# A change to a kernel

A Trainium2 kernel in raw Bass. Each change is traced through the code before it is run; then its result is given, and at the end why.

## The inputs

From the reference program:

~~~python
D_MODEL = 2048
BATCH = 1
SEQ = 256
DEPTH = 1
ATTN_HEADS = 8
ATTN_HEAD_DIM = 128
ATTN_WIDTH = ATTN_HEADS * ATTN_HEAD_DIM
DILATED_PATTERNS = ((128, 1), (512, 4), (2048, 16))
Q_BLOCK = 128
ROPE_THETA = 500000.0
ROT_DIM = ATTN_HEAD_DIM // 4
HGRN_HEADS = 8
HGRN_EXPAND = 128
HGRN_HEAD_V = 128
HGRN_KEY_WIDTH = HGRN_HEADS * HGRN_EXPAND
HGRN_VAL_WIDTH = HGRN_HEADS * HGRN_HEAD_V
HGRN_CHUNK = 64
MIX_WIDTH = ATTN_WIDTH + HGRN_VAL_WIDTH
IN_WIDTH = 3 * ATTN_WIDTH + 2 * HGRN_KEY_WIDTH + 2 * HGRN_VAL_WIDTH
D_FF = 5632
CONV_WIDTH = 3
N_MOD = 6
EPS = 1e-6
kernel_name = "hybrid_dilated_swa_hgrn2_convffn_adaln"
_drawn_inputs = setup_inputs
def setup_inputs(seed: int = 0) -> dict:
    key = jax.random.key(seed)
    ks = jax.random.split(key, 16)
    f32 = jnp.float32
    nrm = lambda k, shape, s: jax.random.normal(k, shape, f32) * s
    x = jax.random.normal(ks[0], (BATCH, SEQ, D_MODEL), f32)
    c = jax.random.normal(ks[1], (BATCH, D_MODEL), f32)
    offset = jax.random.randint(ks[2], (BATCH, 1), 0, 1024, dtype=jnp.int32)
    positions = offset + jnp.arange(SEQ, dtype=jnp.int32)[None, :]
    return {
        "x": x,
        "c": c,
        "positions": positions,
        "w_ada": nrm(ks[3], (DEPTH, D_MODEL, N_MOD * D_MODEL), 0.5 * D_MODEL ** -0.5),
        "b_ada": nrm(ks[4], (DEPTH, N_MOD * D_MODEL), 0.01),
        "norm1_w": 1.0 + nrm(ks[5], (DEPTH, D_MODEL), 0.02),
        "w_in": nrm(ks[6], (DEPTH, D_MODEL, IN_WIDTH), D_MODEL ** -0.5),
        "lb_logits": nrm(ks[7], (DEPTH + 1, HGRN_KEY_WIDTH), 0.5),
        "gnorm_w": 1.0 + nrm(ks[8], (DEPTH, HGRN_HEAD_V), 0.02),
        "w_out": nrm(ks[9], (DEPTH, MIX_WIDTH, D_MODEL), MIX_WIDTH ** -0.5),
        "norm2_w": 1.0 + nrm(ks[10], (DEPTH, D_MODEL), 0.02),
        "w_up": nrm(ks[11], (DEPTH, D_MODEL, 2 * D_FF), D_MODEL ** -0.5),
        "conv_w": nrm(ks[12], (DEPTH, CONV_WIDTH, 2 * D_FF), CONV_WIDTH ** -0.5),
        "conv_b": nrm(ks[13], (DEPTH, 2 * D_FF), 0.01),
        "w_down": nrm(ks[14], (DEPTH, D_FF, D_MODEL), D_FF ** -0.5),
        "final_norm_w": 1.0 + nrm(ks[15], (D_MODEL,), 0.02),
    }
def setup_inputs(seed=0):
    import zlib
    import numpy as np
    out = dict(_drawn_inputs(seed))
    spreads = {}
    factors = {'b_ada': 5.189,
     'norm1_w': 8.0,
     'lb_logits': 7.013,
     'gnorm_w': 8.0,
     'norm2_w': 8.0,
     'conv_b': 39.506,
     'final_norm_w': 7.547}
    for name, (base, spread) in spreads.items():
        noise = np.random.default_rng([zlib.crc32(name.encode()), seed]).standard_normal(out[name].shape)
        drawn = base * np.exp(spread * noise) if base else spread * noise
        out[name] = __import__('jax').numpy.asarray(drawn.astype(out[name].dtype))
    for name, factor in factors.items():
        out[name] = (out[name] * factor).astype(out[name].dtype)
    return out
~~~

## The kernel

This version passes the check below. Parts that the changes do not touch are left out, as marked.

~~~python
from contextlib import ExitStack
import numpy as np
import concourse.bass as bass
from concourse import mybir
F32 = mybir.dt.float32
F32R = mybir.dt.float32r
U8 = mybir.dt.uint8
I32 = mybir.dt.int32
ALU = mybir.AluOpType
ACT = mybir.ActivationFunctionType
AX = mybir.AxisListType
P = 128
SEQ, D, FF = 256, 2048, 5632
KT = D // P
TB = SEQ // P
HEADS, DH = 8, 128
ROT = DH // 4
LEVELS = 8
NF = FF // P
EPS = 1e-6
SCALE = DH ** -0.5
UW = 512
UK = 2
RING = 4
AHEAD = 3
AW = D // 2
HQ, HF, HG, AQ, AK = 0, 8, 16, 24, 32
SH1, SC1, G1, SH2, SC2, G2 = range(6)
class Phase:
    def __init__(self, kind, groups, units, ada, last):
        self.kind, self.groups, self.units, self.ada = kind, groups, units, ada
        self.tiles = 4 if kind == "channel" else 2
        self.unit0, self.tile0, self.pe0, self.ada0, self.chan0 = last
        self.pe_per = units - 1 + self.tiles
# ... lines 35 to 37 left out
                self.ada0 + n * self.ada, self.chan0 + n * self.tiles * (self.kind == "channel"))
def phases():
    at, out = (0, 0, 1, 2 * KT, 0), {}
    for name, kind, groups, units, ada in (
            ("hq_hf", "channel", 4, 8, 8), ("hi", "token", 2, 8, 8), ("hg", "channel", 2, 8, 8),
            ("aq_ak", "channel", 4, 8, 8), ("av", "token", 2, 8, 0), ("out", "token", 4, 8, 0),
            ("up", "channel", 22, 8, 0), ("down", "token", 4, 22, 0)):
        out[name] = Phase(kind, groups, units, ada, at)
        at = out[name].next()
        if name == "up":
            out["up"].ada_pairs = 8
            at = at[:3] + (at[3] + 32,) + at[4:]
# ... lines 50 to 57 stand in the diff
    def do(self, ins):
        ins.then_inc(self.sem, 1)
        self.n += 1
    def wait(self):
        self.eng.wait_ge(self.sem, self.base + self.n)
    def then(self, ins):
        self.do(ins)
        self.wait()
    def enter(self, i, per):
        self.start, self.per, self.base, self.n = self.n, per, self.n + i * per, 0
    def leave(self, times):
        assert self.n == self.per, (self.n, self.per)
        self.base, self.n = 0, self.start + times * self.per
# ... lines 71 to 75 left out
    neg = np.where(m > 0, 0, -1e30).astype(np.float32)
    rot = np.zeros((P, P), np.float32)
# ... lines 78 to 86 left out
def build(nc, x, c, positions, w_ada, b_ada, norm1_w, w_in, lb_logits, gnorm_w, w_out,
          norm2_w, w_up, conv_w, conv_b, w_down, final_norm_w, tab_f32, tab_lv, out):
    PH = phases()
# ... lines 90 to 93 left out
    with ExitStack() as ctx:
        names = {}
        def at(off, name, shape, dt=F32):
            return nc.alloc_sbuf_tensor_at(name, [P] + shape, dt, offset=BASE + off)
        def sem(name):
            names[name] = ctx.enter_context(nc.semaphore(name))
            return names[name]
        BASE = 16512
        K = 1024
# ... lines 103 to 111 left out
        Z = 96 * K
        proj = at(Z, "proj", [40, SEQ])
# ... lines 114 to 116 left out
        x1 = at(Z, "x1", [TB, D])
        g1b = at(Z + 16 * K, "g1b", [D])
        xn = at(Z + 24 * K, "xn", [TB, D])
        vtok = at(Z + 40 * K, "vtok", [TB, 2 * HEADS * DH])
# ... lines 121 to 125 left out
        ytmp = at(Z + 66 * K, "ytmp", [UW])
        tot = at(Z + 72 * K, "tot", [SEQ])
        aT = at(Z + 73 * K, "aT", [3, P])
        hv = at(Z + 75 * K, "hv", [TB, DH])
        osq = at(Z + 76 * K, "osq", [SEQ])
        orstd = at(Z + 77 * K, "orstd", [SEQ])
        onorm = at(Z + 78 * K, "onorm", [SEQ])
# ... lines 133 to 139 stand in the diff
        sinr = at(Z + 88 * K, "sinr", [SEQ])
        rtmp = at(Z + 89 * K, "rtmp", [2, SEQ])
        acc = at(Z + 91 * K, "acc", [D])
        tab = at(Z + 99 * K, "tab", [7 * P + 1])
        lvm = at(Z + 103 * K, "lvm", [LEVELS, P], U8)
# ... lines 145 to 150 left out
        Q = Z + 104 * K
        ident = at(Q, "ident", [P])
        ones = at(Q + 512, "ones", [P])
        evt = at(Z + 111 * K + 864 - 4 * K, "evt", [4, SEQ])
# ... lines 155 to 158 left out
        rot, neg, mult, freq = tab[:, 0:P], tab[:, P:4 * P], tab[:, 4 * P:7 * P], tab[:, 7 * P:7 * P + 1]
        n1w, n2w, lbl = prm[:, 16:32], prm[:, 32:48], prm[:, 48:64]
        gn = prm[:, 64:65]
        cw, cb = prm[:, 65:65 + 264], prm[:, 65 + 264:65 + 352]
        csilu = small[:, 0:16]
        A1, B1, A2, B2 = (small[:, 16 + 16 * j:32 + 16 * j] for j in range(4))
# ... lines 165 to 167 left out
        mx, den = small[:, 124:126], small[:, 126:128]
        rden = small[:, 128:130]
        epsc, scratch = small[:, 130:131], small[:, 131:132]
        bank = ctx.enter_context(nc.psum_tensor("bank", [P, 8, 512], F32))
        ps = [bank[:, b, :] for b in range(8)]
        s_in = sem("s_in")
        s_inc = sem("s_inc")
        s_cst = sem("s_cst")
        s_lvm = sem("s_lvm")
# ... lines 177 to 183 left out
        s_ada = sem("s_ada")
        s_pe = sem("s_pe")
# ... lines 186 to 192 stand in the diff
        s_s = sem("s_s")
        s_p = sem("s_p")
# ... lines 195 to 207 left out
        s_h = sem("s_h")
        s_ang = sem("s_ang")
        s_cs = sem("s_cs")
        s_gates = sem("s_gates")
        s_f = sem("s_f")
# ... lines 213 to 218 stand in the diff
        s_lvC = sem("s_lvC")
        s_scA = sem("s_scA")
# ... lines 221 to 223 left out
        s_aT = sem("s_aT")
        s_cross = sem("s_cross")
        s_crossC = sem("s_crossC")
        s_oT = sem("s_oT")
# ... lines 228 to 233 stand in the diff
        s_smask = sem("s_smask")
        s_smax = sem("s_smax")
        s_prob = sem("s_prob")
        s_pn = sem("s_pn")
        s_pT = sem("s_pT")
        s_pTc = sem("s_pTc")
        s_ao = sem("s_ao")
        s_aoc = sem("s_aoc")
        s_mixhi = sem("s_mixhi")
        s_mix = sem("s_mix")
# ... lines 244 to 302 left out
        def _(gp):
# ... lines 304 to 332 stand in the diff
            gp.wait_ge(s_mix, 2)
            gp.dma_start(x1[:], x_tok).then_inc(s_xre, 16)
            gp.wait_ge(s_h, 2 * KT)
            gp.dma_start(x1_dram, x1[:]).then_inc(s_spill, 16)
            init_acc(acc_g2, G2)
            gp.wait_ge(s_spill, 16)
            gp.wait_ge(s_pe, PH["down"].pe0)
            gp.dma_start(xr[:], x1_dram).then_inc(s_xr, 16)
            gp.dma_start(fnb[:], final_norm_w.rearrange("(o d) -> o d", o=1).to_broadcast([P, D])).then_inc(s_xr, 16)
# ... lines 342 to 348 stand in the diff
                        norm2_w.rearrange("o (r p) -> (o r) p", p=P), lb_logits.rearrange("o (r p) -> (o r) p", p=P),
# ... lines 350 to 355 left out
            def hi_part(slot, count, ready=None):
                act.wait_ge(s_w[slot], count)
                if ready is not None:
                    act.wait_ge(s_pe, ready)
# ... lines 360 to 379 stand in the diff
            act.activation(lbe, lbe, ACT.Exp).then_inc(s_lbe, 1)
            def norm_sums(src, scratch, n):
                for b in range(TB):
# ... lines 383 to 409 left out
            stream("av")
            act.wait_ge(s_evac, PH["aq_ak"].tile0 + 4)
            act.activation(proj[:, HQ:HQ + 8, :], proj[:, HQ:HQ + 8, :], ACT.Silu).then_inc(s_gates, 1)
# ... lines 413 to 437 stand in the diff
            act.wait_ge(s_ms, 1)
            norm_sums(x1, junk, 1)
            h_hi(1)
            ph = PH["up"]
            def ffn_half(i, half, finished):
                pe0 = (i * 2 + half) * ph.pe_per + ph.pe0
# ... lines 444 to 479 left out
        def _(pe):
# ... lines 481 to 503 left out
            def mod_columns(a, col, k0=0, k1=KT, bank0=7):
                for k in range(k0, k1):
                    last = pe.matmul(ps[bank0][:, col + k:col + k + 1], a[:, k * P:(k + 1) * P], ones[:, 0:1],
                                     start=True, stop=True)
                last.then_inc(s_red, 1)
            def channel_group(ph, i, h_done, bank0=0, reuse=4, between=None):
                for j in range(ph.units):
                    slot = (ph.unit0 + j) % RING
                    pe.wait_ge(s_lo, i * ph.units + (ph.unit0 + j + 1 + 4))
# ... lines 513 to 519 stand in the diff
                            kk = j * UK + k
                            pe.matmul(out, whi[:, slot, k, cols], h[:, kk].rearrange("p a t -> p (a t)"),
                                      start=(kk == 0), stop=False, skip_group_check=True)
                            last = pe.matmul(out[:, 0:SEQ], wlo[:, slot, k, cols], h[:, kk, 0, :],
                                             start=False, stop=(kk == KT - 1), skip_group_check=True)
                        if j == ph.units - 1:
                            last.then_inc(s_pe, 1)
                    if j < ph.units - 1:
# ... lines 528 to 539 stand in the diff
                        for k in range(UK):
                            kk = j * UK + k
                            first, end = kk == 0, kk == ph.units * UK - 1
                            pe.matmul(ps[bank0 + b], hi(kk, b), whi[:, slot, k, :], start=first, stop=False)
                            pe.matmul(ps[bank0 + b], hi(kk, b), wlo[:, slot, k, :], start=False, stop=False)
                            last = pe.matmul(ps[bank0 + b], lo(kk, b), whi[:, slot, k, :], start=False, stop=end)
                        if j == ph.units - 1:
                            last.then_inc(s_pe, 1)
                    if j < ph.units - 1:
                        last.then_inc(s_pe, 1)
# ... lines 550 to 554 left out
            pe.wait_ge(s_xTc, KT // 2)
            pe.wait_ge(s_prm, 2)
            def first_columns(q):
                mod_columns(acc, 0, 4 * q, 4 * q + 4, 4 + q)
# ... lines 559 to 586 stand in the diff
                    for l in range(3):
                        last = pe.matmul(ps[4 + b][:, (l + 1) * P:(l + 2) * P], ks[:, l, tok], qp[:, l, tok],
                                         start=True, stop=True)
                last.then_inc(s_scA, 1)
                pe.wait_ge(s_lvB, hd + 1)
                for b in range(TB):
                    tok = slice(b * P, (b + 1) * P)
                    for l in range(3, 7):
                        last = pe.matmul(ps[6 + b][:, (l - 3) * P:(l - 2) * P], ks[:, l, tok], qp[:, l, tok],
                                         start=True, stop=True)
                last.then_inc(s_scB, 1)
                pe.wait_ge(s_lvC, hd + 1)
                pe.wait_ge(s_mA, hd + 1)
                pe.matmul(ps[4][:, 0:P], ks[:, 7, 0:P], qp[:, 7, P:SEQ], start=True, stop=True).then_inc(s_cross, 1)
# ... lines 601 to 645 stand in the diff
                for half in range(2):
                    pe_group = Group(ph, half)
                    channel_group(pe_group, i * 2, KT, 4 * half, 8)
            pe.wait_ge(s_ada, PH["down"].ada0 + 4)
            pe.wait_ge(s_evac, PH["down"].tile0 - 4 + 4)
            mod_row(acc_g2, (0, 1, 2, 3))
# ... lines 652 to 665 stand in the diff
            dve.sem_inc(s_ada, RING)
            dve.sem_inc(s_evac, 4)
# ... lines 668 to 685 left out
            def ada(a, number, slot, count, row):
                dve.wait_ge(s_a[slot], count)
                dve.scalar_tensor_tensor(out=a[:], in0=araw[:, slot], scalar=csilu[:, bass.ds(row, 1)], in1=a[:],
                                         op0=ALU.mult, op1=ALU.add).then_inc(s_ada, 1)
# ... lines 690 to 698 left out
            def ada(a, mine, slot, count, row, half):
                dve.wait_ge(s_a[slot], count)
                dve.wait_ge(s_ada, mine)
                cols = slice(half * AW, (half + 1) * AW)
                dve.scalar_tensor_tensor(out=a[:, cols], in0=araw[:, slot], scalar=csilu[:, bass.ds(row, 1)],
                                         in1=a[:, cols], op0=ALU.mult, op1=ALU.add).then_inc(s_ada, 1)
# ... lines 705 to 724 left out
            def first_columns(q):
                cols = slice(4 * q, 4 * q + 4)
                dve.wait_ge(s_red, 2 * q + 2)
                st.do(dve.tensor_copy(B1[:, cols], ps[4 + q][:, 4 * q:4 * q + 4]))
                dve.scalar_tensor_tensor(out=A1[:, cols], in0=ps[4 + q][:, KT + 4 * q:KT + 4 * q + 4], scalar=1.0,
                                         in1=n1w[:, cols], op0=ALU.add, op1=ALU.mult).then_inc(s_redc, 1)
                dve.wait_ge(s_redc, q + 1)
                st.wait()
# ... lines 733 to 751 left out
            dve.wait_ge(s_xTc, KT // 2)
            h_tiles(0, lambda k: xT[:, k, :], A1, B1)
            def lo_part(unit, slot, ready):
                dve.wait_ge(s_hi, unit)
# ... lines 756 to 796 stand in the diff
            st.then(dve.tensor_tensor(fv, fv, one_lb.unsqueeze(2).to_broadcast([P, 8, SEQ]), ALU.mult))
            st.then(dve.tensor_tensor(fv, fv, lb.unsqueeze(2).to_broadcast([P, 8, SEQ]), ALU.add))
# ... lines 799 to 810 stand in the diff
                lv_sems = {3: s_lvA, 7: s_lvB}
                off = 0
                for l in range(LEVELS - 1):
# ... lines 814 to 828 left out
                    ins = dve.tensor_tensor(kn[:, :, 0], kl[:, :, 0], second.to_broadcast([P, n, w]), ALU.mult)
# ... lines 830 to 833 left out
                    elif l == 5:
                        ins.then_inc(s_lvB, 1)
                        dve.wait_ge(s_lvB, hd + 1)
                        st.wait()
                    elif l == 6:
# ... lines 839 to 844 stand in the diff
                    for part, freed in ((0, s_mA), (1, s_mB)):
                        lv = slice(4 * part, 4 * part + 4)
                        ins = dve.tensor_tensor(msk[:, lv, :], ps[4 + 2 * part + b][:, :].rearrange("p (l t) -> p l t", l=4),
# ... lines 848 to 855 left out
                    else:
                        st.wait()
                    ins = dve.tensor_reduce(aT[:, 2 * b, :], msk[:].rearrange("p l t -> p t l"), AX.X, ALU.add)
                    if b:
# ... lines 860 to 896 stand in the diff
                dve.tensor_scalar(prob[:, 0:P], prob[:, 0:P], rden[:, 0:1], None, ALU.mult).then_inc(s_pn0, 1)
                dve.tensor_scalar(prob[:, P:], prob[:, P:], rden[:, 1:2], None, ALU.mult).then_inc(s_pn, 1)
# ... lines 899 to 904 stand in the diff
            dve.wait_ge(s_red, 11)
            for q in range(4):
                ins = dve.tensor_copy(g1b[:, q * UW:(q + 1) * UW], ps[4 + q][:, :])
# ... lines 908 to 937 stand in the diff
                dst = up if half else gate
                def w(tap, f):
                    return cw[:, bass.ds(i * 4 + (half * NF + tap * 88 + f), 1)]
# ... lines 941 to 953 left out
                elif step == 3:
                    st.wait()
                    for f in range(4):
                        ins = dve.scalar_tensor_tensor(out=dst[:, f, 2:], in0=evt[:, f, :SEQ - 2], scalar=w(0, f),
# ... lines 958 to 997 left out
            for g in range(ph_down.groups):
                pe0 = ph_down.pe0 + g * ph_down.pe_per
                for j in range(AHEAD, ph_down.units + AHEAD):
# ... lines 1001 to 1005 left out
                    if g == 0 and AHEAD + 9 <= j < AHEAD + 13:
# ... lines 1007 to 1009 left out
                        if q < 3:
                            st.do(ins)
                        else:
# ... lines 1013 to 1019 stand in the diff
                    st.wait()
                    dve.tensor_tensor(junk2[:, 0:UW], ps[(4, 6, 0, 2)[g] + b], g2b[:, cols], ALU.mult).then_inc(s_evac, 1)
                    dve.wait_ge(s_evac, ph_down.tile0 + g * 2 + b + 1 + 4)
# ... lines 1023 to 1047 left out
~~~

## The check

Each version is built for the chip and then run in the instruction-level simulator with its race detector on. The run must end, and the outputs must be finite and agree with the reference within bounds. A version can fail by a data race, a semaphore race, a deadlock, NaN or inf, wrong values, a read of memory that it has not written, or a refusal by the build. The simulator fills memory that was never written with NaN and refuses most reads of bytes that still belong to an earlier tile.

## Change 1, to the kernel above

~~~diff
--- before.py
+++ after.py
@@ -50,8 +50,10 @@
     return out
 class Group:
     def __init__(self, ph, n):
-        self.units = ph.units
+        self.kind, self.units, self.tiles, self.pe_per, self.ada = ph.kind, ph.units, ph.tiles, ph.pe_per, ph.ada
         self.unit0, self.tile0 = ph.unit0 + n * ph.units, ph.tile0 + n * ph.tiles
+        self.pe0, self.ada0, self.chan0 = ph.pe0 + n * ph.pe_per, ph.ada0 + n * ph.ada, ph.chan0 + n * ph.tiles
+        self.bank0 = self.tile0 % 8
 class Steps:
     def __init__(self, eng, sem):
         self.eng, self.sem, self.n, self.base = eng, sem, 0, 0
@@ -133,7 +135,10 @@
         aq = at(Z + 79 * K, "aq", [SEQ])
         avh = at(Z + 80 * K, "avh", [TB, DH])
         smask = at(Z + 81 * K, "smask", [3 * P])
-        msk = at(Z + 81 * K, "msk", [LEVELS, P])
+        lvl = at(Z + 81 * K, "lvl", [LEVELS, P])
+        acc_c = at(Z + 72 * K, "acc_c", [D])
+        msk = at(64 * K, "msk", [LEVELS, P])
+        rtmp8 = at(68 * K, "rtmp8", [8, SEQ])
         prob = at(Z + 83 * K, "prob", [3 * P])
         probT = at(Z + 85 * K, "probT", [3 * P])
         cosr = at(Z + 87 * K, "cosr", [SEQ])
@@ -186,7 +191,7 @@
         s_evt = sem("s_evt")
         s_evac = sem("s_evac")
         s_acc = sem("s_acc")
-        s_accz = sem("s_accz")
+        s_acc_c = sem("s_acc_c")
         s_red = sem("s_red")
         s_redc = sem("s_redc")
         s_v = sem("s_v")
@@ -213,6 +218,7 @@
         s_rotP = sem("s_rotP")
         s_rotU = sem("s_rotU")
         s_rope = sem("s_rope")
+        s_rope0 = sem("s_rope0")
         s_hv = sem("s_hv")
         s_lvA = sem("s_lvA")
         s_lvB = sem("s_lvB")
@@ -228,6 +234,7 @@
         s_osq = sem("s_osq")
         s_oss = sem("s_oss")
         s_orstd = sem("s_orstd")
+        s_oc = sem("s_oc")
         s_hdone = sem("s_hdone")
         s_aqv = sem("s_aqv")
         s_S = sem("s_S")
@@ -304,29 +311,30 @@
             st = Steps(gp, s_p)
             gp.memset(ones[:], 1.0).then_inc(s_cst, 1)
             gp.memset(epsc, EPS).then_inc(s_cst, 1)
-            def init_acc(a, mod):
+            def init_acc(a, mod, done=s_acc):
                 st.then(gp.memset(a[:], 0.0))
-                gp.dma_start(a[0:1, :], b_ada[:, mod * D:(mod + 1) * D]).then_inc(s_acc, 16)
+                gp.dma_start(a[0:1, :], b_ada[:, mod * D:(mod + 1) * D]).then_inc(done, 16)
             init_acc(acc, SH1)
             init_acc(acc_b, SC1)
             for t in range(3):
                 gp.dma_start(rows[0:88, 1 + t, :], conv_w[0, t].rearrange("(r p) -> r p", p=P)).then_inc(s_in, 16)
             gp.dma_start(rows[0:88, 4, :], conv_b.rearrange("o (r p) -> (o r) p", p=P)).then_inc(s_in, 16)
             gp.dma_start(tab[:], tab_f32[:, P:]).then_inc(s_in, 16)
-            gp.dma_start(msk[:].rearrange("p l t -> p (l t)"), tab_lv).then_inc(s_in, 16)
+            gp.dma_start(lvl[:].rearrange("p l t -> p (l t)"), tab_lv).then_inc(s_in, 16)
             gp.dma_start(rtmp[0:ROT, 0, :].bitcast(I32), positions.to_broadcast([ROT, SEQ])).then_inc(s_in, 16)
             gp.wait_ge(s_in, 7 * 16)
-            gp.tensor_copy(lvm[:], msk[:]).then_inc(s_lvm, 1)
-            for red, mod in ((8, SH2), (9, SC2), (10, G1)):
-                gp.wait_ge(s_red, red)
-                init_acc(acc, mod)
-            gp.wait_ge(s_evac, PH["hg"].tile0 + 4)
+            gp.tensor_copy(lvm[:], lvl[:]).then_inc(s_lvm, 1)
+            gp.wait_ge(s_red, 8)
+            init_acc(acc, SH2)
+            init_acc(acc_c, SC2, s_acc_c)
+            gp.wait_ge(s_red, 9)
+            init_acc(acc, G1)
+            gp.wait_ge(s_evac, PH["out"].tile0 + 4)
+            gp.wait_ge(s_red, 10)
+            gp.wait_ge(s_rope, 1)
             with gp.Fori(0, HEADS) as hd:
                 gp.wait_ge(s_oT, hd + 1)
                 gp.tensor_copy(hv[:], vtok[:, :, bass.ds(hd * DH, DH)]).then_inc(s_hv, 1)
-            gp.wait_ge(s_evac, PH["out"].tile0 + 4)
-            gp.wait_ge(s_rope, 1)
-            with gp.Fori(0, HEADS) as hd:
                 gp.wait_ge(s_ao, hd + 1)
                 gp.tensor_copy(aq[:], proj[:, bass.ds(hd + AQ, 1), :].rearrange("p a t -> p (a t)")).then_inc(s_aqv, 1)
                 gp.tensor_copy(avh[:], vtok[:, :, bass.ds(hd * DH + HEADS * DH, DH)]).then_inc(s_aqv, 1)
@@ -342,7 +350,7 @@
         @block.scalar
         def _(act):
             st = Steps(act, s_s)
-            for start in (s_aoc,):
+            for start in (s_aoc, s_orstd):
                 act.sem_inc(start, 1)
             r0 = 0
             for src in (c.rearrange("o (r p) -> (o r) p", p=P), norm1_w.rearrange("o (r p) -> (o r) p", p=P),
@@ -360,20 +368,22 @@
                 act.activation(whi[:, slot], wraw[:, slot], ACT.Copy).then_inc(s_hi, 1)
             def hi_ahead(unit0, units, i, j, pe0, loads):
                 hi_part((unit0 + j) % RING, i * loads + ((unit0 + j) // RING + 1) * 16, pe0 + (j - AHEAD))
-            def lo_columns(pair):
-                act.activation(evt[:, 2 * pair:2 * pair + 2], bank[:, 2 * pair:2 * pair + 2, 256:512], ACT.Copy).then_inc(s_evt, 1)
+            def lo_columns(pair, bank0):
+                b = bank0 + 2 * pair
+                act.activation(evt[:, 2 * pair:2 * pair + 2], bank[:, b:b + 2, 256:512], ACT.Copy).then_inc(s_evt, 1)
             def stream(name):
-                ph = PH[name]
-                n = ph.units
-                with act.Fori(0, ph.groups) as i:
-                    pe0 = i * ph.pe_per + ph.pe0
-                    for j in range(AHEAD, n + AHEAD):
-                        if j == n + AHEAD - 1 and ph.kind == "channel":
-                            for pair in range(2):
-                                act.wait_ge(s_pe, pe0 + (n - 1 + 2 * pair + 2))
-                                act.wait_ge(s_evac, i * 4 + (ph.tile0 + 2 * pair - 2 + 4))
-                                lo_columns(pair)
-                        hi_ahead(ph.unit0, n, i, j, pe0, n // RING * 16)
+                with act.Fori(0, PH[name].groups // 2) as turn:
+                    i = turn * 2
+                    for ph in (PH[name], Group(PH[name], 1)):
+                        pe0 = i * ph.pe_per + ph.pe0
+                        n = ph.units
+                        for j in range(AHEAD, n + AHEAD):
+                            if j == n + AHEAD - 1 and ph.kind == "channel":
+                                for pair in range(2):
+                                    act.wait_ge(s_pe, pe0 + (n - 1 + 2 * pair + 2))
+                                    act.wait_ge(s_evac, i * 4 + (ph.tile0 + 2 * pair - 2 + 4))
+                                    lo_columns(pair, ph.tile0 % 8)
+                            hi_ahead(ph.unit0, n, i, j, pe0, n // RING * 16)
             act.wait_ge(s_prm, 1)
             act.activation(csilu, prm[:, 0:16], ACT.Silu).then_inc(s_csilu, 1)
             act.wait_ge(s_lbd, 1)
@@ -413,25 +423,27 @@
             act.activation(proj[:, HG:HG + 8, :], proj[:, HG:HG + 8, :], ACT.Silu).then_inc(s_gates, 1)
             act.activation(proj[:, HF:HF + 8, :], proj[:, HF:HF + 8, :], ACT.Sigmoid).then_inc(s_gates, 1)
             with act.Fori(0, HEADS) as hd:
+                act.wait_ge(s_smax, hd + 1)
+                act.activation(prob[:, 0:P], smask[:, 0:P], ACT.Exp, bias=mx[:, 0:1], scale=SCALE).then_inc(s_prob, 1)
+                act.activation(prob[:, P:], smask[:, P:], ACT.Exp, bias=mx[:, 1:2], scale=SCALE).then_inc(s_prob, 1)
                 act.wait_ge(s_cross, hd + 2)
                 act.activation(aT[:, 1, :], ps[4][:, 0:P], ACT.Copy).then_inc(s_crossC, 1)
                 act.wait_ge(s_oT, hd + 2)
-                act.activation(osq[:], ps[5][:, 0:SEQ], ACT.Square).then_inc(s_osq, 1)
+                act.activation(proj[:, bass.ds(hd + HQ, 1), :].rearrange("p a t -> p (a t)"), ps[3][:, 0:SEQ],
+                               ACT.Copy).then_inc(s_oc, 1)
+                act.activation(osq[:], ps[3][:, 0:SEQ], ACT.Square).then_inc(s_osq, 1)
+                act.wait_ge(s_pT, hd + 2)
+                act.activation(probT[:], ps[1][:, 0:3 * P], ACT.Copy).then_inc(s_pTc, 1)
                 act.wait_ge(s_oss, hd + 1)
-                act.wait_ge(s_hdone, hd + 1)
-                act.activation(orstd[:], ps[6][:, 0:SEQ], ACT.Sqrt, bias=epsc, scale=1.0 / DH).then_inc(s_orstd, 1)
-            with act.Fori(0, HEADS) as hd:
-                act.wait_ge(s_smax, hd + 1)
-                act.activation(prob[:, 0:P], smask[:, 0:P], ACT.Exp, bias=mx[:, 0:1], scale=SCALE).then_inc(s_prob, 1)
-                act.activation(prob[:, P:], smask[:, P:], ACT.Exp, bias=mx[:, 1:2], scale=SCALE).then_inc(s_prob, 1)
-                act.wait_ge(s_pT, hd + 2)
-                act.activation(probT[:], ps[5][:, 0:3 * P], ACT.Copy).then_inc(s_pTc, 1)
+                act.activation(proj[:, bass.ds(hd + HF, 1), :].rearrange("p a t -> p (a t)"), ps[3][:, SEQ:2 * SEQ],
+                               ACT.Sqrt, bias=epsc, scale=1.0 / DH).then_inc(s_orstd, 1)
                 act.wait_ge(s_ao, hd + 2)
-                act.activation(proj[:, bass.ds(hd + AQ, 1), :].rearrange("p a t -> p (a t)"), ps[6][:, 0:SEQ],
+                act.activation(proj[:, bass.ds(hd + AQ, 1), :].rearrange("p a t -> p (a t)"), ps[2][:, 0:SEQ],
                                ACT.Copy).then_inc(s_aoc, 1)
             act.wait_ge(s_aoc, HEADS + 1)
-            act.wait_ge(s_hdone, HEADS + 1)
+            act.wait_ge(s_aT, HEADS)
             act.activation(h[:, 0:8, 0, :], proj[:, AQ:AQ + 8, :], ACT.Copy).then_inc(s_mixhi, 1)
+            act.wait_ge(s_hdone, 1)
             act.activation(h[:, 8:16, 0, :], proj[:, HG:HG + 8, :], ACT.Copy).then_inc(s_mixhi, 1)
             stream("out")
             act.wait_ge(s_evac, PH["up"].tile0 + 4)
@@ -513,7 +525,7 @@
                     pe.wait_ge(s_h, h_done + UK * (j + 1))
                     for f in range(4):
                         out = ps[bank0 + f]
-                        if j == 0:
+                        if j == 0 and (ph.tile0 >= 8 or not isinstance(i, int)):
                             pe.wait_ge(s_evac, i * 4 + (ph.tile0 + f - reuse + 1 + 4))
                         cols = slice(f * P, (f + 1) * P)
                         for k in range(UK):
@@ -528,12 +540,12 @@
                         last.then_inc(s_pe, 1)
                     if between:
                         between(j)
-            def token_group(ph, i, hi, lo, unit0=None, bank0=2, reuse=2, ready=None):
+            def token_group(ph, i, hi, lo, unit0=None, bank0=2, reuse=2, ready=None, ready_sem=s_h):
                 for j in range(ph.units):
                     slot = (ph.unit0 + j) % RING if unit0 is None else (unit0 + j) % RING
                     pe.wait_ge(s_lo, i * ph.units + (ph.unit0 + j + 1 + 4))
                     if ready:
-                        pe.wait_ge(s_h, ready(j))
+                        pe.wait_ge(ready_sem, ready(j))
                     for b in range(TB):
                         if j == 0:
                             pe.wait_ge(s_evac, i * 2 + (ph.tile0 + b - reuse + 1 + 4))
@@ -559,28 +571,47 @@
                 mod_columns(acc_b, KT, 4 * q, 4 * q + 4, 4 + q)
             first_columns(0)
             first_columns(1)
-            channel_group(PH["hq_hf"], 0, 0, between=lambda j: first_columns(2 + j // 2) if j in (0, 2) else None)
-            with pe.Fori(1, PH["hq_hf"].groups) as i:
-                channel_group(PH["hq_hf"], i, 0)
+            def groups(name, first=0):
+                with pe.Fori(first, PH[name].groups // 2) as turn:
+                    for ph in (PH[name], Group(PH[name], 1)):
+                        channel_group(ph, turn * 2, 0, ph.tile0 % 8, 8)
+            channel_group(PH["hq_hf"], 0, 0, 0, 8, between=lambda j: first_columns(2 + j // 2) if j in (0, 2) else None)
+            pe.wait_ge(s_redc, 4)
+            channel_group(Group(PH["hq_hf"], 1), 0, 0, 4, 8)
+            groups("hq_hf", 1)
+            token_group(PH["hi"], 0, h_hi, h_lo, bank0=0, reuse=8)
             pe.wait_ge(s_ada, PH["hi"].ada0 + 4)
-            pe.wait_ge(s_redc, 4)
+            pe.wait_ge(s_evac, PH["hi"].tile0 + 4)
             mod_columns(acc, 0)
-            with pe.Fori(0, PH["hi"].groups) as i:
-                token_group(PH["hi"], i, h_hi, h_lo)
-            with pe.Fori(0, PH["hg"].groups) as i:
-                channel_group(PH["hg"], i, 0)
+            token_group(Group(PH["hi"], 1), 0, h_hi, h_lo, bank0=2, reuse=8)
+            pe.wait_ge(s_redc, 5)
+            groups("hg")
+            groups("aq_ak")
+            token_group(PH["av"], 0, h_hi, h_lo, bank0=4, reuse=8)
+            def rotated(part):
+                for b in range(4):
+                    a = (AQ, AK)[part] + 2 * b
+                    last = pe.matmul(ps[b], rot, proj[:, a:a + 2, :].rearrange("p a t -> p (a t)"), start=True, stop=True)
+                last.then_inc(s_rotP, 1)
+            pe.wait_ge(s_evac, PH["av"].tile0 + 4)
+            rotated(0)
+            token_group(Group(PH["av"], 1), 0, h_hi, h_lo, bank0=6, reuse=8)
             pe.wait_ge(s_ada, PH["aq_ak"].ada0 + 4)
-            mod_columns(acc, KT)
-            with pe.Fori(0, PH["aq_ak"].groups) as i:
-                channel_group(PH["aq_ak"], i, 0)
-            with pe.Fori(0, PH["av"].groups) as i:
-                token_group(PH["av"], i, h_hi, h_lo)
+            pe.wait_ge(s_evac, PH["av"].tile0 + 2 + 4)
+            mod_columns(acc_c, KT, bank0=4)
+            pe.wait_ge(s_rotU, 2)
+            rotated(1)
             pe.wait_ge(s_f, 1)
-            pe.wait_ge(s_redc, 5)
+            pe.wait_ge(s_redc, 6)
+            pe.wait_ge(s_rope, 1)
             with pe.Fori(0, HEADS) as hd:
                 q_h = proj[:, bass.ds(hd + HQ, 1), :].rearrange("p a t -> p (a t)")
+                k_h = proj[:, bass.ds(hd + AK, 1), :].rearrange("p a t -> p (a t)")
+                pe.wait_ge(s_aqv, hd * 2 + 2)
+                pe.wait_ge(s_smask, hd + 1)
+                pe.matmul(ps[0][:, 0:P], aq[:, 0:P], k_h[:, 0:P], start=True, stop=True)
+                pe.matmul(ps[0][:, P:3 * P], aq[:, P:SEQ], k_h, start=True, stop=True).then_inc(s_S, 1)
                 pe.wait_ge(s_lvA, hd + 1)
-                pe.wait_ge(s_hdone, hd + 1)
                 for b in range(TB):
                     tok = slice(b * P, (b + 1) * P)
                     pe.matmul(ps[4 + b][:, 0:P], ks[:, 0, tok], q_h[:, tok], start=True, stop=True)
@@ -601,45 +632,35 @@
                 pe.wait_ge(s_aT, hd + 1)
                 pe.wait_ge(s_crossC, hd + 1)
                 pe.wait_ge(s_hv, hd + 1)
-                pe.matmul(ps[5][:, 0:SEQ], hv[:, 0, :], aT[:, 0:2, :].rearrange("p a t -> p (a t)"),
+                pe.wait_ge(s_orstd, hd + 1)
+                pe.matmul(ps[3][:, 0:SEQ], hv[:, 0, :], aT[:, 0:2, :].rearrange("p a t -> p (a t)"),
                           start=True, stop=False, skip_group_check=True)
-                pe.matmul(ps[5][:, P:SEQ], hv[:, 1, :], aT[:, 2, :], start=False, stop=True,
+                pe.matmul(ps[3][:, P:SEQ], hv[:, 1, :], aT[:, 2, :], start=False, stop=True,
                           skip_group_check=True).then_inc(s_oT, 1)
-                pe.wait_ge(s_osq, hd + 1)
-                pe.matmul(ps[6][:, 0:SEQ], ones[:], osq[:], start=True, stop=True).then_inc(s_oss, 1)
-            pe.wait_ge(s_evac, PH["av"].tile0 + 4)
-            pe.wait_ge(s_hdone, HEADS + 1)
-            with pe.Fori(0, 8) as j:
-                pe.wait_ge(s_rotU, j + 1)
-                pe.matmul(ps[7][:, :], rot, proj[:, bass.ds(j * 2 + AQ, 2), :].rearrange("p a t -> p (a t)"),
-                          start=True, stop=True).then_inc(s_rotP, 1)
-            with pe.Fori(0, HEADS) as hd:
-                k_h = proj[:, bass.ds(hd + AK, 1), :].rearrange("p a t -> p (a t)")
-                pe.wait_ge(s_aqv, hd * 2 + 2)
-                pe.wait_ge(s_smask, hd + 1)
-                pe.matmul(ps[4][:, 0:P], aq[:, 0:P], k_h[:, 0:P], start=True, stop=True)
-                pe.matmul(ps[4][:, P:3 * P], aq[:, P:SEQ], k_h, start=True, stop=True).then_inc(s_S, 1)
                 pe.wait_ge(s_pn, hd + 1)
                 for t in range(3):
-                    last = pe.transpose(ps[5][:, t * P:(t + 1) * P], prob[:, t * P:(t + 1) * P], ident[:])
+                    last = pe.transpose(ps[1][:, t * P:(t + 1) * P], prob[:, t * P:(t + 1) * P], ident[:])
                 last.then_inc(s_pT, 1)
+                pe.wait_ge(s_osq, hd + 1)
+                pe.matmul(ps[3][:, SEQ:2 * SEQ], ones[:], osq[:], start=True, stop=True).then_inc(s_oss, 1)
                 pe.wait_ge(s_pTc, hd + 1)
                 pe.wait_ge(s_aoc, hd + 1)
-                pe.matmul(ps[6][:, 0:SEQ], avh[:, 0, :], probT[:, 0:SEQ], start=True, stop=False, skip_group_check=True)
-                pe.matmul(ps[6][:, P:SEQ], avh[:, 1, :], probT[:, SEQ:], start=False, stop=True,
+                pe.matmul(ps[2][:, 0:SEQ], avh[:, 0, :], probT[:, 0:SEQ], start=True, stop=False, skip_group_check=True)
+                pe.matmul(ps[2][:, P:SEQ], avh[:, 1, :], probT[:, SEQ:], start=False, stop=True,
                           skip_group_check=True).then_inc(s_ao, 1)
             def mod_row(a, banks):
                 for q in range(4):
                     last = pe.matmul(ps[banks[q]][:, :], ones[:], a[:, q * UW:(q + 1) * UW], start=True, stop=True)
                 last.then_inc(s_red, 1)
             pe.wait_ge(s_ada, PH["av"].ada0 + 4)
+            mod_row(acc, (4, 5, 6, 7))
             pe.wait_ge(s_aoc, HEADS + 1)
-            mod_row(acc, (4, 5, 6, 7))
-            pe.wait_ge(s_mix, 2)
-            with pe.Fori(0, PH["out"].groups) as i:
-                token_group(PH["out"], i, h_hi, h_lo)
+            with pe.Fori(0, PH["out"].groups // 2) as turn:
+                for ph in (PH["out"], Group(PH["out"], 1)):
+                    token_group(ph, turn * 2, h_hi, h_lo, bank0=ph.tile0 % 4, reuse=4,
+                                ready=lambda j: 1 + (j * UK * P) // (HEADS * DH), ready_sem=s_mix)
             pe.wait_ge(s_xn, 2)
-            pe.wait_ge(s_redc, 7)
+            pe.wait_ge(s_redc, 8)
             x_transposes(xn, 1)
             ph = PH["up"]
             with pe.Fori(0, ph.groups // 2) as i:
@@ -652,14 +673,14 @@
             ph = PH["down"]
             for g in range(ph.groups):
                 if g == 2:
-                    pe.wait_ge(s_redc, 8)
+                    pe.wait_ge(s_redc, 9)
                 token_group(ph, g, lambda k, b: act_hi[:, k, b * P:(b + 1) * P], lambda k, b: act_lo[:, k, b * P:(b + 1) * P],
                             ph.unit0 + g * ph.units, (4, 6, 0, 2)[g], 2 if g == 0 else 6,
                             lambda j: 2 * KT + (UK * j) // 4 + 1)
         @block.vector
         def _(dve):
             st = Steps(dve, s_v)
-            for start in (s_hdone, s_smask, s_rotU):
+            for start in (s_smask, s_rotU):
                 dve.sem_inc(start, 1)
             dve.sem_inc(s_convu, 1)
             dve.sem_inc(s_lo, RING)
@@ -756,41 +777,55 @@
                 dve.wait_ge(s_pe, ready)
                 dve.tensor_tensor(wlo[:, slot], wraw[:, slot], whi[:, slot].bitcast(F32), ALU.subtract).then_inc(s_lo, 1)
             def stream(name, acc_of=None, row0=0, tiles_at=0, cols_at=0):
-                ph = PH[name]
-                n = ph.units
-                with dve.Fori(0, ph.groups) as i:
-                    pe0 = i * ph.pe_per + ph.pe0
-                    for j in range(AHEAD, n + AHEAD):
-                        if j == n + AHEAD - 1:
-                            for t in range(0, ph.tiles, 2):
-                                if ph.kind == "channel":
-                                    dve.wait_ge(s_evt, i * 2 + (ph.chan0 // 2 + t // 2 + 1))
-                                    dve.tensor_tensor(proj[:, bass.ds(i * 4 + (tiles_at + t), 2), :], bank[:, t:t + 2, 0:SEQ],
-                                                      evt[:, t:t + 2], ALU.add).then_inc(s_evac, 2)
-                                else:
-                                    for b in range(TB):
-                                        dve.wait_ge(s_pe, pe0 + (n - 1 + b + 1))
-                                        dve.tensor_copy(vtok[:, b, bass.ds(i * UW + cols_at, UW)], ps[2 + b]).then_inc(s_evac, 1)
-                        lo_part(i * n + (ph.unit0 + j + 1), j % RING, pe0 + (j - AHEAD))
-                        if ph.ada:
-                            a = j - AHEAD
-                            ada(acc_of, i * 8 + (ph.ada0 + a - 1 + 4), a % RING, i * 32 + ((ph.ada0 - 2 * KT + a) // RING + 1) * 16,
-                                i * 4 + (row0 + a // 2), a % 2)
+                with dve.Fori(0, PH[name].groups // 2) as turn:
+                    i = turn * 2
+                    for g, ph in enumerate((PH[name], Group(PH[name], 1))):
+                        pe0 = i * ph.pe_per + ph.pe0
+                        n, bank0 = ph.units, ph.tile0 % 8
+                        for j in range(AHEAD, n + AHEAD):
+                            if j == n + AHEAD - 1:
+                                for t in range(0, ph.tiles, 2):
+                                    if ph.kind == "channel":
+                                        dve.wait_ge(s_evt, i * 2 + (ph.chan0 // 2 + t // 2 + 1))
+                                        dve.tensor_tensor(proj[:, bass.ds(i * 4 + (tiles_at + 4 * g + t), 2), :],
+                                                          bank[:, bank0 + t:bank0 + t + 2, 0:SEQ],
+                                                          evt[:, t:t + 2], ALU.add).then_inc(s_evac, 2)
+                                    else:
+                                        for b in range(TB):
+                                            dve.wait_ge(s_pe, pe0 + (n - 1 + b + 1))
+                                            dve.tensor_copy(vtok[:, b, bass.ds(i * UW + (cols_at + g * UW), UW)],
+                                                            ps[bank0 + b]).then_inc(s_evac, 1)
+                            lo_part(i * n + (ph.unit0 + j + 1), j % RING, pe0 + (j - AHEAD))
+                            if ph.ada:
+                                a = j - AHEAD
+                                ada(acc_of, i * 8 + (ph.ada0 + a - 1 + 4), a % RING,
+                                    i * 32 + ((ph.ada0 - 2 * KT + a) // RING + 1) * 16, i * 4 + (row0 + 4 * g + a // 2), a % 2)
             dve.wait_ge(s_acc, 48)
             stream("hq_hf", acc, 0, HQ)
+            dve.wait_ge(s_acc_c, 16)
+            stream("hi", acc_c, 0, 0, 0)
+            dve.wait_ge(s_red, 9)
+            dve.tensor_copy(B2, ps[7][:, 0:KT]).then_inc(s_redc, 1)
+            stream("hg", acc_c, 8, HG)
             dve.wait_ge(s_acc, 64)
-            dve.wait_ge(s_red, 9)
-            st.do(dve.tensor_copy(B2, ps[7][:, 0:KT]))
-            stream("hi", acc, 0, 0, 0)
-            stream("hg", acc, 8, HG)
-            dve.wait_ge(s_acc, 80)
-            dve.wait_ge(s_red, 10)
-            dve.scalar_tensor_tensor(out=A2, in0=ps[7][:, KT:2 * KT], scalar=1.0, in1=n2w, op0=ALU.add,
-                                     op1=ALU.mult).then_inc(s_redc, 1)
             dve.wait_ge(s_redc, 5)
-            dve.wait_ge(s_v, st.n)
             stream("aq_ak", acc, 0, AQ)
             stream("av", None, 0, 0, HEADS * DH)
+            dve.wait_ge(s_cs, 2)
+            for part in range(2):
+                heads = proj[0:ROT, (AQ, AK)[part]:(AQ, AK)[part] + 8, :]
+                if part:
+                    dve.wait_ge(s_rope0, 1)
+                dve.wait_ge(s_rotP, part + 1)
+                dve.tensor_tensor(rtmp8[0:ROT], bank[0:ROT, 0:4, :].rearrange("p b (a t) -> p (b a) t", a=2),
+                                  sinr[0:ROT].unsqueeze(1).to_broadcast([ROT, 8, SEQ]), ALU.mult).then_inc(s_rotU, 1)
+                dve.wait_ge(s_rotU, part + 2)
+                st.then(dve.tensor_tensor(heads, heads, cosr[0:ROT].unsqueeze(1).to_broadcast([ROT, 8, SEQ]), ALU.mult))
+                dve.tensor_tensor(heads, heads, rtmp8[0:ROT], ALU.add).then_inc(s_rope if part else s_rope0, 1)
+            dve.wait_ge(s_red, 10)
+            dve.scalar_tensor_tensor(out=A2, in0=ps[4][:, KT:2 * KT], scalar=1.0, in1=n2w, op0=ALU.add,
+                                     op1=ALU.mult).then_inc(s_redc, 1)
+            dve.wait_ge(s_redc, 6)
             dve.wait_ge(s_gates, 3)
             dve.wait_ge(s_lvm, 1)
             fv, qv = proj[:, HF:HF + 8, :], proj[:, HQ:HQ + 8, :]
@@ -799,12 +834,10 @@
             dve.tensor_scalar(qv, qv, SCALE, None, ALU.mult).then_inc(s_f, 1)
             dve.wait_ge(s_f, 1)
             with dve.Fori(0, HEADS) as hd:
-                st.enter(hd, 38)
+                st.enter(hd, 42)
                 f_h = proj[:, bass.ds(hd + HF, 1), :].rearrange("p a t -> p (a t)")
                 q_h = proj[:, bass.ds(hd + HQ, 1), :].rearrange("p a t -> p (a t)")
-                g_h = proj[:, bass.ds(hd + HG, 1), :].rearrange("p a t -> p (a t)")
                 dve.wait_ge(s_cross, hd + 1)
-                dve.wait_ge(s_hdone, hd + 1)
                 st.do(dve.tensor_scalar(ks[:, 0], f_h, -1.0, 1.0, ALU.mult, ALU.add))
                 st.then(dve.tensor_tensor(qp[:, 0], q_h, f_h, ALU.mult))
                 seg = f_h
@@ -839,6 +872,13 @@
                         ins.then_inc(s_lvC, 1)
                     else:
                         st.then(ins)
+                dve.wait_ge(s_S, hd + 1)
+                dve.wait_ge(s_pT, hd + 1)
+                dve.tensor_tensor(smask[:], ps[0][:, 0:3 * P], neg, ALU.add).then_inc(s_smask, 1)
+                dve.wait_ge(s_smask, hd + 2)
+                st.do(dve.tensor_reduce(mx[:, 0:1], smask[:, 0:P], AX.X, ALU.max))
+                st.then(dve.tensor_reduce(mx[:, 1:2], smask[:, P:], AX.X, ALU.max))
+                dve.tensor_scalar(mx, mx, -SCALE, None, ALU.mult).then_inc(s_smax, 1)
                 dve.wait_ge(s_scA, hd + 1)
                 dve.wait_ge(s_scB, hd + 1)
                 for b in range(TB):
@@ -860,37 +900,8 @@
                         ins.then_inc(s_aT, 1)
                     else:
                         st.then(ins)
-                dve.wait_ge(s_orstd, hd + 1)
-                st.then(dve.reciprocal(osq[:], orstd[:]))
-                st.then(dve.tensor_tensor(onorm[:], ps[5][:, 0:SEQ], osq[:], ALU.mult))
-                dve.scalar_tensor_tensor(out=g_h, in0=onorm[:], scalar=gn, in1=g_h, op0=ALU.mult,
-                                         op1=ALU.mult).then_inc(s_hdone, 1)
-            st.leave(HEADS)
-            dve.wait_ge(s_cs, 2)
-            with dve.Fori(0, 8) as j:
-                st.enter(j, 2)
-                pair = proj[0:ROT, bass.ds(j * 2 + AQ, 2), :]
-                dve.wait_ge(s_rotP, j + 1)
-                st.do(dve.tensor_tensor(rtmp[0:ROT], ps[7][0:ROT, :].rearrange("p (a t) -> p a t", a=2),
-                                        sinr[0:ROT].unsqueeze(1).to_broadcast([ROT, 2, SEQ]), ALU.mult))
-                st.do(dve.tensor_tensor(pair, pair, cosr[0:ROT].unsqueeze(1).to_broadcast([ROT, 2, SEQ]), ALU.mult))
-                st.wait()
-                dve.tensor_tensor(pair, pair, rtmp[0:ROT], ALU.add).then_inc(s_rotU, 1)
-                dve.wait_ge(s_rotU, j + 2)
-            st.leave(8)
-            dve.sem_inc(s_rope, 1)
-            with dve.Fori(0, HEADS) as hd:
-                st.enter(hd, 6)
-                dve.wait_ge(s_S, hd + 1)
-                dve.wait_ge(s_pT, hd + 1)
-                dve.tensor_tensor(smask[:], ps[4][:, 0:3 * P], neg, ALU.add).then_inc(s_smask, 1)
-                dve.wait_ge(s_smask, hd + 2)
-                st.do(dve.tensor_reduce(mx[:, 0:1], smask[:, 0:P], AX.X, ALU.max))
-                st.then(dve.tensor_reduce(mx[:, 1:2], smask[:, P:], AX.X, ALU.max))
-                dve.tensor_scalar(mx, mx, -SCALE, None, ALU.mult).then_inc(s_smax, 1)
                 dve.wait_ge(s_prob, hd * 2 + 2)
-                st.do(dve.tensor_tensor(prob[:], prob[:], mult, ALU.mult))
-                st.wait()
+                st.then(dve.tensor_tensor(prob[:], prob[:], mult, ALU.mult))
                 st.do(dve.tensor_reduce(den[:, 0:1], prob[:, 0:P], AX.X, ALU.add))
                 st.then(dve.tensor_reduce(den[:, 1:2], prob[:, P:], AX.X, ALU.add))
                 st.then(dve.reciprocal(rden, den))
@@ -899,6 +910,11 @@
             st.leave(HEADS)
             dve.wait_ge(s_mixhi, 1)
             dve.tensor_tensor(h[:, 0:8, 1, :], proj[:, AQ:AQ + 8, :], h[:, 0:8, 0, :].bitcast(F32), ALU.subtract).then_inc(s_mix, 1)
+            ov, rv, gv = proj[:, HQ:HQ + 8, :], proj[:, HF:HF + 8, :], proj[:, HG:HG + 8, :]
+            dve.wait_ge(s_orstd, HEADS + 1)
+            st.then(dve.reciprocal(rv, rv))
+            st.then(dve.tensor_tensor(ov, ov, rv, ALU.mult))
+            dve.scalar_tensor_tensor(out=gv, in0=ov, scalar=gn, in1=gv, op0=ALU.mult, op1=ALU.mult).then_inc(s_hdone, 1)
             dve.wait_ge(s_mixhi, 2)
             dve.tensor_tensor(h[:, 8:16, 1, :], proj[:, HG:HG + 8, :], h[:, 8:16, 0, :].bitcast(F32), ALU.subtract).then_inc(s_mix, 1)
             dve.wait_ge(s_mix, 2)
@@ -908,30 +924,32 @@
                 if q < 3:
                     st.do(ins)
             ins.then_inc(s_redc, 2)
-            dve.wait_ge(s_redc, 7)
+            dve.wait_ge(s_redc, 8)
             st.wait()
             dve.wait_ge(s_xre, 16)
             ph = PH["out"]
-            with dve.Fori(0, ph.groups) as i:
-                st.enter(i, 2)
-                pe0 = i * ph.pe_per + ph.pe0
-                for j in range(AHEAD, 8 + AHEAD):
-                    lo_part(i * 8 + (ph.unit0 + j + 1), j % RING, pe0 + (j - AHEAD))
-                for b in range(TB):
-                    cols = bass.ds(i * UW, UW)
-                    dve.wait_ge(s_pe, pe0 + (7 + b + 1))
-                    st.wait()
-                    dve.tensor_tensor(ytmp[:], ps[2 + b][:, :], g1b[:, cols], ALU.mult).then_inc(s_evac, 1)
-                    dve.wait_ge(s_evac, i * 2 + (ph.tile0 + b + 1 + 4))
-                    st.do(dve.tensor_tensor(x1[:, b, cols], x1[:, b, cols], ytmp[:], ALU.add))
-            st.leave(ph.groups)
+            with dve.Fori(0, ph.groups // 2) as turn:
+                st.enter(turn, 4)
+                i = turn * 2
+                for g, ph in enumerate((PH["out"], Group(PH["out"], 1))):
+                    pe0 = i * ph.pe_per + ph.pe0
+                    for j in range(AHEAD, 8 + AHEAD):
+                        lo_part(i * 8 + (ph.unit0 + j + 1), j % RING, pe0 + (j - AHEAD))
+                    for b in range(TB):
+                        cols = bass.ds(i * UW + g * UW, UW)
+                        dve.wait_ge(s_pe, pe0 + (7 + b + 1))
+                        st.wait()
+                        dve.tensor_tensor(ytmp[:], ps[ph.tile0 % 4 + b][:, :], g1b[:, cols], ALU.mult).then_inc(s_evac, 1)
+                        dve.wait_ge(s_evac, i * 2 + (ph.tile0 + b + 1 + 4))
+                        st.do(dve.tensor_tensor(x1[:, b, cols], x1[:, b, cols], ytmp[:], ALU.add))
+            st.leave(PH["out"].groups // 2)
             st.wait()
             dve.sem_inc(s_ms, 1)
             x_normed(xn, x1, 1).then_inc(s_xn, 1)
             h_tiles(1, lambda k: ps[4 + (k // 2) % 4][:, (k % 2) * SEQ:(k % 2 + 1) * SEQ], A2, B2,
                     lambda k: KT // 2 + k // 2 + 1)
             dve.wait_ge(s_spill, 16)
-            dve.wait_ge(s_acc, 96)
+            dve.wait_ge(s_acc, 80)
             ph = PH["up"]
             chan_groups = ph.chan0 // 4 * 2
             def conv_step(i, half, step):
@@ -1013,7 +1031,7 @@
                             ins.then_inc(s_redc, 1)
                 if g == 0:
                     dve.wait_ge(s_xr, 32)
-                    dve.wait_ge(s_redc, 8)
+                    dve.wait_ge(s_redc, 9)
                 for b in range(TB):
                     cols = slice(g * UW, (g + 1) * UW)
                     dve.wait_ge(s_pe, pe0 + ph_down.units - 1 + b + 1)
~~~

### Trace

1. Hunks in order.
   - `Group` gains pe0, ada0, chan0 and kind.
   - `msk` moves to 64K and `rtmp8` is placed at 68K. `lvl` takes over Z+81K, and `acc_c` sits at Z+72K to Z+80K.
   - Semaphores: `s_acc_c`, `s_rope0` and `s_oc` are new, and `s_accz` goes.
   - GpSimd: accumulator order changes and the two head loops merge.
   - ACT: `stream` runs in pairs of groups, the head loops merge, and `s_orstd` starts at 1.
   - PE: 8-bank rotation, `rotated`, merged heads on banks 0 to 7, and `out` gated on `s_mix`.
   - DVE: paired streams, two wide rope steps, 42 steps per head, and gating moved after the loop.

2. Group arithmetic. Tiles start at hq_hf 0, hi 16, hg 20, aq_ak 28, av 44, out 48, up 56. `tile0 % 8` gives banks 0/4 (hq_hf), 0/2 (hi), 4/0 (hg), 4/0 (aq_ak) and 4/6 (av). ACT, DVE and PE all use the same value.

3. Does `reuse=8` match the last user of each bank?
   - For hq_hf turn 1, tile f is the last user of bank f.
   - hi group 0 waits for 8+b, banks 0 and 1. Group 1 waits for 10+b, banks 2 and 3.
   - hg waits for 12+f (banks 4 to 7), then 16+f, and tiles 16 to 19 sit in banks 0 to 3.
   - av waits for 36+b and 38+b, banks 4 to 7.
   - hq_hf group 1 has tile0 = 4 and an int index, so it skips the evac wait. Banks 4 to 7 held the first columns, and `pe.wait_ge(s_redc, 4)` covers them. All match.

4. Counts inside the streams. Slot loads use `i * 32 + ((unit0+j)//RING+1)*16`; the second group's unit0 is 8 larger, which adds 32. The ada row is `i*4 + row0 + 4*g + a//2`: at turn 1, g=1 it covers 12 to 15. `s_evt` uses chan0+4, two further. `evt` reuse waits for tile0+2*pair-2, which covers the evacuation of the same pair in the previous channel group. The counts agree.

5. Accumulators.
   - `s_acc` runs 16, 32, 48 (SH2), 64 (G1), 80 (G2), and DVE waits for 48, 64 and 80.
   - SC2 uses its own `s_acc_c` 16, so its DMA cannot fill another wait.
   - `s_red` is 8 after the first columns, 9 for `acc`, 10 for `acc_c`, 11 for the row and 12 for G2.
   - `s_redc` is 4, then B2 5, A2 6, g1b 8, g2b 9. The new waits of 5, 6, 8 and 9 agree.
   - G1's memset waits for `s_red` 9, which comes after the last matmul that reads SH2.

6. Does moving `mod_columns(acc, 0)` between the hi groups lock up? PE waits `s_evac` 20, meaning all of hq_hf is evacuated. DVE reaches that without hi. DVE's `s_red` 9 wait comes after stream hi, and PE increments it before hi group 1. Bank 7 is read after PE has written banks 2 and 3, and hg waits for `s_redc` 5. No cycle.

7. `acc_c` shares bytes with `tot`, `aT`, `hv`, `osq` and `aq`. GpSimd's loop waits for `s_red` 10 and so does DVE. ACT's aT and osq writes follow PE's cross and oT, which follow these. Earlier tenants of Z+72K stand in lines left out, and the printed lines show none.

8. Rope. `rotated(0)` waits for evac 48, so aq_ak is in `proj` and banks 0 to 3 are free. The mult reads `bank[0:ROT, 0:4]` as [32,8,256], matching `rtmp8` in shape. `s_rotU` starts at 1 and becomes 2, and PE's `wait_ge(s_rotU, 2)` guards the overwrite. `rtmp8` is rewritten only after `s_rope0` 1. `acc_c` columns go to bank 4 after evac 50, which is av group 0 (banks 4 and 5). PE's head loop waits for `s_rope` 1 and `s_redc` 6. Closed.

9. What lives at 64K to 76K? The declarations are left out. The added `act.wait_ge(s_aT, HEADS)` before the `h` write orders the last `msk` use before it. DVE writes `rtmp8` only after evacuating av, whose matmuls read `h` last. Nothing printed conflicts.

10. Head loop, PE and DVE. The removed `s_hdone` wait guarded scores in banks 4 to 7. Head hd+1 writes them after `s_lvA`/`s_lvB`, which DVE issues after its mask reads of head hd. ACT's read of bank 4 is covered by `s_crossC`. Bank 3 is rewritten only after `s_orstd` hd+1, which starts at 1 and follows the copy, Square and Sqrt. Bank 0 waits for `s_smask`, bank 1 for `s_pTc` and bank 2 for `s_aoc`.

11. Is `s_oc` with no waiter a race on `proj` HQ? DVE and PE finish reading q_h before `s_aT` and `s_oT`, so the write is late enough. The later reader waits for `s_orstd` 9, incremented by a later ACT instruction. The Trainium skill describes ScalarE's queue as strict FIFO, and the kernel's own `s_pn0`, followed by a wait on `s_pn` only, has the same shape. The Sqrt write into HF comes after DVE's last use of f_h through the same chain.

12. Cycle within a head. PE goes S, scores, cross, oT, transposes, oss, ao. ACT goes exp, cross copy, oT copies, probT, Sqrt, ao copy. DVE goes levels, smax, masks/aT, probabilities. Exp needs smax, which needs only S. PE's oT needs aT and the cross copy, both of which precede it. Transposes need `s_pn`, after exp. At hd=0, and at hd=7 with orstd 8 then 9, every wait can be met.

13. Step count: 38 - 2 (reciprocal, product) + 2 + 1 + 2 + 1 = 42. In `out`, 2 groups times 2 gives 4, matching `enter(turn, 4)`.

14. After the loop, `s_mixhi` 1 leads to `s_mix` 1. Then DVE forms ov*rv*g and increments `s_hdone` to 1, ACT copies and DVE raises `s_mix` to 2. `s_hdone` has no initial increment now, so 1 means the real write. The x1 DMA and g1b wait for `s_mix` 2, after the last reads of HQ, HF and HG. In `out`, j=0..3 waits for 1 (h tiles 0 to 7) and j=4..7 waits for 2.

15. `out` banks are 0/2 with reuse 4: turn 1 waits for 48+b. At its start, banks 0 to 3 are free by `s_aoc` 9 and the chains before it. The row uses banks 4 to 7. `up` nominally waits only for tile 48+f, but `pe.wait_ge(s_xn, 2)` implies that tiles 52 to 55 are evacuated.

16. Weighing: no fault follows from the printed lines. The riskiest new access is ACT overwriting `proj` HQ/HF inside the head loop; it is closed by `s_aT` into `s_oT`/`s_oss`, and for the reader by `dve.wait_ge(s_orstd, HEADS + 1)`. The remaining doubt is the unseen tenants of 64K and Z+72K. The forecast is a pass.

Verdict before the run: it passes the check (chance of passing: 80 in 100).

### Result

The version passed the check.

## Why change 1 passed

A near version failed with a semaphore race:

~~~text
SemaphoreRace: Pool (I-1617) increments semaphore 124:s_acc from 48 to 64 and is not ordered after DVE (I-6835)'s wait for it >= 48, which can be met by Pool (I-1614) (incremented it to 48) and also by this update: on hardware the wait may pass after either.
~~~

From that version to this one:

~~~diff
--- before.py
+++ after.py
@@ -192,5 +192,5 @@
         s_evac = sem("s_evac")
         s_acc = sem("s_acc")
-        s_accz = sem("s_accz")
+        s_acc_c = sem("s_acc_c")
         s_red = sem("s_red")
         s_redc = sem("s_redc")
@@ -312,7 +312,7 @@
             gp.memset(ones[:], 1.0).then_inc(s_cst, 1)
             gp.memset(epsc, EPS).then_inc(s_cst, 1)
-            def init_acc(a, mod):
+            def init_acc(a, mod, done=s_acc):
                 st.then(gp.memset(a[:], 0.0))
-                gp.dma_start(a[0:1, :], b_ada[:, mod * D:(mod + 1) * D]).then_inc(s_acc, 16)
+                gp.dma_start(a[0:1, :], b_ada[:, mod * D:(mod + 1) * D]).then_inc(done, 16)
             init_acc(acc, SH1)
             init_acc(acc_b, SC1)
@@ -327,5 +327,5 @@
             gp.wait_ge(s_red, 8)
             init_acc(acc, SH2)
-            init_acc(acc_c, SC2)
+            init_acc(acc_c, SC2, s_acc_c)
             gp.wait_ge(s_red, 9)
             init_acc(acc, G1)
@@ -803,10 +803,10 @@
             dve.wait_ge(s_acc, 48)
             stream("hq_hf", acc, 0, HQ)
-            dve.wait_ge(s_acc, 64)
+            dve.wait_ge(s_acc_c, 16)
             stream("hi", acc_c, 0, 0, 0)
             dve.wait_ge(s_red, 9)
             dve.tensor_copy(B2, ps[7][:, 0:KT]).then_inc(s_redc, 1)
             stream("hg", acc_c, 8, HG)
-            dve.wait_ge(s_acc, 80)
+            dve.wait_ge(s_acc, 64)
             dve.wait_ge(s_redc, 5)
             stream("aq_ak", acc, 0, AQ)
@@ -950,5 +950,5 @@
                     lambda k: KT // 2 + k // 2 + 1)
             dve.wait_ge(s_spill, 16)
-            dve.wait_ge(s_acc, 96)
+            dve.wait_ge(s_acc, 80)
             ph = PH["up"]
             chan_groups = ph.chan0 // 4 * 2
~~~

The easiest place to break was the pair of bias loads that GpSimd now issues back to back: `init_acc(acc, SH2)` and `init_acc(acc_c, SC2, s_acc_c)`. Nothing makes the second DMA follow DVE's `dve.wait_ge(s_acc, 48)` or the first DMA's increment.

In the near version both incremented `s_acc`, to 48 and then to 64. The message names exactly this: the increment from 48 to 64 is not ordered after the wait for 48, which either update can meet. The Trainium skill's DMA page gives the same rule for the chip: with two DMAs in flight on one semaphore, the later one's early engine completions can fill the earlier one's count. DVE could then start `stream("hq_hf", acc, 0, HQ)` before the SH2 row had landed in `acc`.

The passing version gives SC2 its own `s_acc_c`, waited for by `dve.wait_ge(s_acc_c, 16)` before `stream("hi", acc_c, 0, 0, 0)`. The next increment of `s_acc`, for G1, follows `gp.wait_ge(s_red, 9)`. PE raises `s_red` to 9 only after `pe.wait_ge(s_ada, PH["hi"].ada0 + 4)`, so after DVE's ada steps of hq_hf, which come after the wait for 48. The later waits drop to 64 and 80 to match.

The trace in hindsight. The forecast was right. Step 5 decided it: "SC2 uses its own `s_acc_c` 16, so its DMA cannot fill another wait", with the 16, 48, 64, 80 counts and the `s_red` 9 gate on G1. Step 16 ranked the `proj` overwrite as riskiest instead, though the near version broke at step 5's place.

Step 10 is true but loose in "Bank 0 waits for `s_smask`, bank 1 for `s_pTc`": PE's transposes into bank 1 stand before `pe.wait_ge(s_pTc, hd + 1)`; the previous head's wait, through program order, protects them.

Steps 7 and 9 rested on left-out declarations for Z+72K and 64K; the pass settles those doubts for the simulator.

To carry over. When a change issues two DMAs back to back on one semaphore and a wait takes the first one's count alone, check that the second increment is ordered after the wait for the first or after the increments which that wait counts, or that each DMA has its own semaphore with the later wait values recounted.
